# A change to a kernel

A Trainium2 kernel in raw Bass. Each change is traced through the code before it is run; then its result is given, and at the end why.

## The inputs

From the reference program:

~~~python
D_MODEL = 1024
BATCH = 1
SEQ = 512
DEPTH = 1
N_META = 16
GRID_W = 64
NA_WIN_ROWS = 8
NA_WIN_COLS = 16
NA_HEADS = 8
NA_HEAD_DIM = 64
NA_WIDTH = NA_HEADS * NA_HEAD_DIM
GLA_HEADS = 4
GLA_DK = 64
GLA_DV = 128
GLA_KW = GLA_HEADS * GLA_DK
GLA_VW = GLA_HEADS * GLA_DV
GLA_GATE_RANK = 16
GLA_GATE_TAU = 16.0
GLA_CHUNK = 64
MIX_WIDTH = NA_WIDTH + GLA_VW
IN_COLS = 3 * NA_WIDTH + 2 * GLA_KW + 2 * GLA_VW + 2 * GLA_GATE_RANK
D_FF = 2816
CONV_W = 3
RMS_EPS = 1e-6
N_HEADS = 8
HEAD_DIM = 64
ATTN_WIDTH = N_HEADS * HEAD_DIM
IDX_HEADS = 8
IDX_DIM = 64
TOPK_MAX = 256
Q_BLOCK = 128
CONV_CH = 512
CONV_WIDTH = 31
D_FF_2 = -(-8 * D_MODEL // (3 * 256)) * 256
N_MOD = 6
EPS = 1e-6
_drawn_inputs = setup_inputs
def setup_inputs(seed=0):
    out = dict(first_inputs(seed))
    for name, value in second_inputs(seed + 1).items():
        if name != "x":
            out[name + "_2"] = value
    return out
def setup_inputs(seed=0):
    import zlib
    import numpy as np
    out = dict(_drawn_inputs(seed))
    spreads = {}
    factors = {'ffn_conv_b': 3.201,
     'norm_mix_g_2': 8.0,
     'b_dw_2': 23.913,
     'conv_ln_g_2': 37.753,
     'conv_ln_b_2': 39.032,
     'norm_ffn_g_2': 8.0,
     'b_ada_2': 4.335,
     'norm_final_g_2': 7.697}
    for name, (base, spread) in spreads.items():
        noise = np.random.default_rng([zlib.crc32(name.encode()), seed]).standard_normal(out[name].shape)
        drawn = base * np.exp(spread * noise) if base else spread * noise
        out[name] = __import__('jax').numpy.asarray(drawn.astype(out[name].dtype))
    for name, factor in factors.items():
        out[name] = (out[name] * factor).astype(out[name].dtype)
    return out
~~~

## The kernel

This version passes the check below. Parts that the changes do not touch are left out, as marked.

~~~python
import numpy as np
import concourse.bass as bass
from concourse import mybir
from contextlib import ExitStack
F32 = mybir.dt.float32
F32R = mybir.dt.float32r
I32 = mybir.dt.int32
ALU = mybir.AluOpType
ACT = mybir.ActivationFunctionType
AX = mybir.AxisListType
P = 128
D = 1024
# ... lines 13 to 45 left out
UNITS = [("z", 1), ("q_gl", 2), ("k_gl", 2), ("v_gl", 4), ("q_na", 4), ("k_na", 4), ("v_na", 4),
         ("g_gl", 4), ("w_o", 8), ("ffn_in", 2 * JF), ("ffn_out", 24),
         ("u2", 8), ("qi2", 4), ("ki2", 1), ("wi2", 1), ("q2", 4), ("k2", 4), ("v2", 4),
         ("ga2", 8), ("gb2", 8), ("proj2", 8), ("out2", 8), ("ffn_in2", 2 * JF), ("ffn_out2", 24)]
# ... lines 50 to 67 left out
def build(nc, wstream, ada, hT, vecs, consts, masks, scanm, bias, up, out):
    ctx = ExitStack()
    with ctx:
# ... lines 71 to 87 left out
        ones = sb("ones", [P, P], at); at += 512
# ... lines 89 to 93 left out
        def v(name, k=0, n=1):
            return vec[:, VCOL[name] + k:VCOL[name] + k + n]
        csilu = small[:, 0:8]
# ... lines 97 to 144 left out
        sc = sb("sc", [P, 3, 2, 400], arena(QGL))
        vT = sb("vT", [P, 4, T], arena(TX))
        pt = sb("pt", [P, 2, 2, 512], arena(QGL + 9600))
        otok = sb("otok", [P, 2, 512], arena(QGL + 17792))
        osq = sb("osq", [P, 512], arena(QGL + 21888))
        yhi = sb("yhi", [P, JF, SEQ], arena(0), F32R)
        ylo = sb("ylo", [P, JF, SEQ], arena(45056), F32R)
        FB = 90112
        av = sb("av", [P, 3, FT + 4], arena(FB))
        ag = sb("ag", [P, 3, FT + 4], arena(FB + 6240))
        tv = sb("tv", [P, 3, SEQ], arena(FB + 12480))
        tg = sb("tg", [P, 3, SEQ], arena(FB + 18624))
        yf = sb("yf", [P, 3, SEQ], arena(FB + 24768))
        m1 = sb("m1", [P, KD, FT], arena(0))
        sq2 = sb("sq2", [P, 2, T], arena(FB))
        ub2 = sb("ub2", [P, 2, T], arena(FB + 4224))
        rstd2 = sb("rstd2", [P, T], arena(FB + 8448))
        m2 = sb("m2", [P, KD, SEQ], U_AT)
        ada_in = sb("ada_in", [P, ADA_RING, 1024], U_AT + 16384)
        ada_acc = sb("ada_acc", [P, NMOD * 1024], arena(FB))
        sq3 = sb("sq3", [P, 2, SEQ], arena(FB + 24768))
        rstd3 = sb("rstd3", [P, SEQ], arena(FB + 28864))
        ub3 = sb("ub3", [P, 2, SEQ], arena(0))
        z2 = sb("z2", [P, 4, CONV_W - 1 + SEQ], arena(0))
        ch = sb("ch", [P, 4, SEQ], arena(0), F32R)
        cacc = sb("cacc", [P, 4, SEQ], arena(8704))
        cl = sb("cl", [P, 4, SEQ], arena(8704), F32R)
        sgm = sb("sgm", [P, 2, SEQ], arena(16896))
        rt = sb("rt", [P, 2, SEQ], arena(16896))
        q2 = sb("q2_", [P, 4, SEQ], arena(20992))
        k2 = sb("k2_", [P, 4, SEQ], arena(29184))
        qi2 = sb("qi2_", [P, 4, SEQ], arena(37376))
        ki2 = sb("ki2_", [P, SEQ], arena(45568))
        v2 = sb("v2_", [P, 4, 512], arena(47616))
        mh = sb("mh", [P, KD, SEQ], arena(20992), F32R)
        ml = sb("ml", [P, KD, SEQ], arena(72320), F32R)
        yab = sb("yab", [P, 4, SEQ], arena(47616))
        wi2 = sb("wi2_", [P, 4, 8], arena(55808))
        sga = sb("sga", [P, KD, SEQ], arena(55936))
        sgb = [sb("sgb0", [P, 4, SEQ], arena(37376)), sb("sgb1", [P, 4, SEQ], arena(109696))]
        scb = sb("scb", [P, 1152], arena(72320))
        S2 = sb("S2", [P, 3, SEQ], arena(76928))
        pt2 = sb("pt2", [P, 2, SEQ], arena(83072))
        otok2 = sb("otok2", [P, 512], arena(87168))
        sq4 = sb("sq4", [P, 2, T], arena(76928))
        ub4 = sb("ub4", [P, 2, T], arena(81152))
        rstd4 = sb("rstd4", [P, T], arena(85376))
        dtab = sb("dtab", [P, 896], arena(89216))
        caus = sb("caus", [P, P], arena(92800))
        ah = sb("ah", [P, 4, SEQ], arena(93312), F32R)
        al = sb("al", [P, 4, SEQ], arena(101504), F32R)
        v2T = sb("v2T", [P, 4, SEQ], arena(93312))
        wi2T = sb("wi2T", [8, SEQ], arena(101504))
        lnt = sb("lnt", [P, 2, SEQ], arena(109696))
        lnr = sb("lnr", [P, SEQ], arena(113792))
        res = sb("res", [P, KD, SEQ], U_AT)
        G = ctx.enter_context(nc.psum_tensor("G", [P, 2, 2, 512], F32))
        B4 = ctx.enter_context(nc.psum_tensor("B4", [P, 4, 512], F32))
        def norm_halves(W):
            return (1, W) if W <= 512 else (2, W // 2)
        ROWS4 = [(0, META + SEQ // 2), (META + SEQ // 2, SEQ // 2)]
        NORMS = {"mix_pre": (0, T), "mix_post": (1, FT), "ffn_pre": (2, FT), "ffn_post": (3, SEQ),
                 "mix2": (4, SEQ), "ffn2": (5, SEQ), "final": (6, SEQ)}
        ADDED = ("mix_post", "ffn_post", "ffn2", "final")
        SPLITS = {"mix_pre": 0, "mix": 1, "ffn_pre": 2, "mix2": 3, "ffn2": 4}
        def ada_pieces(c):
            return range(min(NMOD * KD, 7 * c), min(NMOD * KD, 7 * (c + 1)))
        GLA_FIRST = (4, 5, 6, 7, 0, 1, 2, 3)
        def unadded(norm):
            return sum(1 for n, (r, _w) in NORMS.items() if n not in ADDED and r < NORMS[norm][0])
        def scratch(norm):
            return {"mix_pre": (sq1, ub1, rstd1), "ffn_post": (sq3, ub3, rstd3),
                    "mix2": (sq4, ub4, rstd4)}.get(norm, (sq2, ub2, rstd2))
        block = ctx.enter_context(nc.Block())
        @block.sync
# ... lines 220 to 227 stand in the diff
                sp.dma_start(raw[:, i, :], wstream[bass.ds(n, 1), :, :].rearrange("a p n -> p (a n)"))\
                    .then_inc(s[f"unit_in{i}"], 16)
            for n in range(RING):
                load_unit(n, n, None)
            sp.dma_start(ident[:, :], consts[:, 0:P]).then_inc(s["ident_in"], 16)
            sp.dma_start(scan_keep[:, :, :], scanm).then_inc(s["gla_in"], 16)
            sp.dma_start(upt[:, :], up).then_inc(s["up_in"], 16)
            sp.dma_start(gmask[:, :, :], masks).then_inc(s["gmask_in"], 16)
            sp.dma_start(biasn[:, :, :], bias).then_inc(s["bias_in"], 16)
            sp.dma_start(wmask[:, :, :], consts[:, 2 * P:2 * P + 192].rearrange("p (a w) -> p a w", a=4))\
                .then_inc(s["wmask_in"], 16)
            with sp.Fori(1, NUNIT // RING) as i:
                for r in range(RING):
                    load_unit(RING * i + r, r, RING * i + r - (RING - 1))
            for n in range(NUNIT // RING * RING, NUNIT):
                load_unit(n, n % RING, n - (RING - 1))
            for k in range(KD):
                sp.wait_ge(s["res_done"], k + 1)
                sp.dma_start(out[:, k, :], res[:, k, :]).then_inc(s["stored"], 16)
            sp.wait_ge(s["stored"], 16 * KD)
        @block.gpsimd
        def _(pool):
            pool.memset(one_col[:, :], 1.0).then_inc(s["one_col"], 1)
            pool.wait_ge(s["one_col"], 1)
            def split_unit(n, i, arrived):
                pool.wait_ge(s[f"unit_in{i}"], arrived)
                pool.tensor_tensor(whi[:, i, :], raw[:, i, :], one_col[:, 0:1].broadcast_to([P, BLK * P]),
                                   ALU.mult).then_inc(s["unit_hi"], 1)
                pool.wait_ge(s["unit_hi"], n + 1)
                pool.tensor_tensor(wlo[:, i, :], raw[:, i, :], whi[:, i, :].bitcast(F32), ALU.subtract)\
                    .then_inc(s["unit_split"], 1)
            for n in range(RING):
                split_unit(n, n, 16)
            with pool.Fori(1, NUNIT // RING) as i:
                for r in range(RING):
                    pool.wait_ge(s["unit_used"], RING * i + r - (RING - 1))
                    split_unit(RING * i + r, r, 16 * i + 16)
            for n in range(NUNIT // RING * RING, NUNIT):
                pool.wait_ge(s["unit_used"], n - (RING - 1))
                split_unit(n, n % RING, 16 * (n // RING) + 16)
        @block.tensor
        def _(pe):
            def sums(norm, between=None):
                r, W = NORMS[norm]
                nh, hw = norm_halves(W)
                if norm in ADDED:
                    pe.wait_ge(s["sq_added"], (KD - 1) * (ADDED.index(norm) + 1))
                    for x in range(nh):
                        last = pe.matmul(B4[:, x, 0:hw], ones[:, :], scratch(norm)[2][:, x * hw:(x + 1) * hw],
                                         start=True, stop=True)
                    last.then_inc(s["ss_ps"], 1)
                    return
                for k in range(KD):
                    pe.wait_ge(s["sq_done"], KD * r + k + 1)
                    for x in range(nh):
                        last = pe.matmul(B4[:, x, 0:hw], ones[:, :], scratch(norm)[0][:, k % 2, x * hw:(x + 1) * hw],
                                         start=(k == 0), stop=(k == KD - 1))
                    last.then_inc(s["sq_used"], 1)
                    if between:
                        between(k)
            def split_ready(group, k):
                pe.wait_ge(s["ulo_done"], KD * SPLITS[group] + k + 1)
            def unit_ready(n):
                pe.wait_ge(s["unit_split"], n + 1)
            def tile_free(t, at_least=2):
                pe.wait_ge(s["evac_done"], t - 1)
            def product(dst, slot, blocks, hi, lo, off, W, first=True, last=True, ready=None, halves=None):
                nh, hw = norm_halves(W)
                halves = halves or [(x * hw, hw) for x in range(nh)]
                for i, (b, k) in enumerate(blocks):
                    if ready:
                        ready(k)
                    for j, (w, u) in enumerate(((whi, hi), (whi, lo), (wlo, hi))):
                        for x, (x0, xw) in enumerate(halves):
# ... lines 302 to 313 left out
            pe.wait_ge(s["ones_in"], 16)
# ... lines 315 to 397 left out
                for par in range(2):
                    for hp in range(2):
                        hh = 2 * hp + par
                        pe.matmul(G[:, i % 2, par, hp * P:hp * P + n], vgl[0:n, i, hh * DV:(hh + 1) * DV],
                                  Amat[0:n, i % 2, (2 * par + hp) * P:(2 * par + hp) * P + n],
                                  start=True, stop=False)
                        for x, c in enumerate(chunks):
                            cn, ct = chunk_place(c)[2:]
                            for d in range(2):
                                last = pe.matmul(G[:, i % 2, par, hp * P + x * CHUNK:hp * P + x * CHUNK + cn],
                                                 S[par * DK:(par + 1) * DK, d, c, hp, :],
                                                 qdec[par * DK:(par + 1) * DK, 2 * d + hp, ct:ct + cn],
                                                 start=False, stop=(d == 1 and x == len(chunks) - 1))
                last.then_inc(s["ogl_ps"], 1)
            pe.wait_ge(s["state_done"], 4 * (NCHUNK - 1))
            gla_scores(0)
            for i in range(5):
                if i < 4:
                    gla_scores(i + 1)
                gla_values(i)
            pe.wait_ge(s["ogl_done"], 5)
            pe.wait_ge(s["amat_done"], 5)
            for hh in range(GLA_H):
                pe.wait_ge(s["gsq_done"], hh + 1)
                for x in range(2):
                    bank = B4[:, 2 * (hh % 2) + x, 0:T // 2] if hh < 2 else G[:, hh % 2, x, 0:T // 2]
                    last = pe.matmul(bank, ones[:, :], gsq[:, hh, x * (T // 2):(x + 1) * (T // 2)],
                                     start=True, stop=True)
                last.then_inc(s["gss_ps"], 1)
            def na_scores(st):
                a, hp = st // 4, st % 4
                c0, W = na_window(a)
                if st >= 2:
                    pe.wait_ge(s["na_s"], st - 1)
                else:
                    pe.wait_ge(s["gln_done"], st + 1)
                for par in range(2):
                    bank = 2 * (st % 2) + par
                    q = qna[par * DH:(par + 1) * DH, hp, META + P * a:META + P * (a + 1)]
                    pe.matmul(B4[:, bank, 0:8 * W], q,
                              kna[par * DH:(par + 1) * DH, hp, META + 8 * c0:META + 8 * (c0 + W)],
                              start=True, stop=True)
                    last = pe.matmul(B4[:, bank, 8 * W:8 * W + META], q, kna[par * DH:(par + 1) * DH, hp, 0:META],
                                     start=True, stop=True)
                last.then_inc(s["na_s_ps"], 1)
            def na_transposes(st):
                nb = na_window(st // 4)[1] // 16
                W = 16 * nb
                if st >= 1:
                    pe.wait_ge(s["na_pt0"], st)
                    pe.wait_ge(s["na_pt1"], st)
                for par in range(2):
                    pe.wait_ge(s["na_p"], 2 * st + par + 1)
                    for b in range(nb):
                        pe.transpose(G[:, 0, par, b * P:(b + 1) * P], sc[:, st % 3, par, b * P:(b + 1) * P], ident[:, :])
                    pe.transpose(G[0:META, 0, par, 384:512], sc[:, st % 3, par, 8 * W:8 * W + META], ident[:, :])\
                        .then_inc(s["na_t_ps"], 1)
            def na_values(st):
                a, hp = st // 4, st % 4
                c0, W = na_window(a)
                nb = W // 16
                for par in range(2):
                    hh = 2 * hp + par
                    pe.wait_ge(s["na_pt1" if par else "na_pt0"], st + 1)
                    if st % 4 == 0 and par == 0 and a >= 2:
                        pe.wait_ge(s["na_evac"], a - 1)
                    for b in range(nb):
                        pe.matmul(G[:, 1, a % 2, hh * DH:(hh + 1) * DH], pt[:, st % 2, par, b * P:(b + 1) * P],
                                  vna[:, c0 // 16 + b, hh * DH:(hh + 1) * DH], start=(b == 0), stop=False)
                    pe.matmul(G[:, 1, a % 2, hh * DH:(hh + 1) * DH], pt[0:META, st % 2, par, 384:512],
                              vna[0:META, 4, hh * DH:(hh + 1) * DH], start=False, stop=True)\
                        .then_inc(s["na_o_ps"], 1)
            def na_turn(a, n=P):
                bank = G[:, 1, a % 2] if a < 3 else B4[:, 3 if a == 3 else 0]
                pe.wait_ge(s["na_otok"], a + 1)
                for f in range(4):
                    last = pe.transpose(bank[:, f * P:f * P + n], otok[0:n, a % 2, f * P:(f + 1) * P], ident[0:n, 0:n])
                last.then_inc(s["na_turned"], 1)
            for st in range(21):
                if st < 16:
                    na_scores(st)
                if st == 1:
                    pe.wait_ge(s["gln_done"], 4)
                if 1 <= st <= 16:
                    na_transposes(st - 1)
                if 2 <= st <= 17:
                    na_values(st - 2)
                if st >= 8 and st % 4 == 0:
                    na_turn(st // 4 - 2)
                if st == 16:
                    pe.wait_ge(s["na_s"], 15)
                    for par in range(2):
                        for hp in range(4):
                            last = pe.matmul(B4[0:META, par, hp * META:(hp + 1) * META],
                                             qna[par * DH:(par + 1) * DH, hp, 0:META],
                                             kna[par * DH:(par + 1) * DH, hp, 0:META], start=True, stop=True)
                    last.then_inc(s["meta_s_ps"], 1)
                if st == 17:
                    pe.wait_ge(s["meta_e"], 1)
                    pe.wait_ge(s["na_s"], 16)
                    for hh in range(NA_H):
                        last = pe.transpose(B4[0:META, 2, hh * META:(hh + 1) * META],
                                            sc[0:META, 1, 0, hh * META:(hh + 1) * META], ident[0:META, 0:META])
                    last.then_inc(s["meta_t_ps"], 1)
                if st == 18:
                    pe.wait_ge(s["meta_pt"], 1)
                    pe.wait_ge(s["na_evac"], 3)
                    for hh in range(NA_H):
                        i = 4 * (hh % 2) + hh // 2
                        last = pe.matmul(G[0:META, 1, 0, hh * DH:(hh + 1) * DH], pt[0:META, 0, 0, i * META:(i + 1) * META],
                                         vna[0:META, 4, hh * DH:(hh + 1) * DH], start=True, stop=True)
                    last.then_inc(s["na_o_ps"], 1)
            na_turn(4, META)
            for i in range(8):
                fm_tile(U0["w_o"] + i, T0["w_o"] + i, FT0, FT, group="mix" if i == 0 else None, order=GLA_FIRST)
            sums("mix_post")
            sums("ffn_pre")
            def ffn_pair(name, p, x, group=None, W=FT):
                for half in range(2):
                    n = U0[name] + 2 * p + half
                    t = T0[name] + 2 * p + half
                    pe.wait_ge(s["unit_split"], n + 1)
                    pe.wait_ge(s["evac_done"], t - 1)
                    product(G[:, (T0[name] + half) % 2], (U0[name] + 2 * x + half) % RING, [(k, k) for k in range(KD)],
                            uhi, ulo, 0, W,
                            ready=(lambda k: split_ready(group, k)) if group and half == 0 else None)\
                        .then_inc(s["unit_used"], 1)
            def ffn_in(name, group, W):
                for p in range(4):
                    ffn_pair(name, p, p, group if p == 0 else None, W)
                with pe.Fori(0, (JF - 4) // 3) as i:
                    for r in range(3):
                        ffn_pair(name, 3 * i + 4 + r, 4 + r, None, W)
            def ffn_out(name):
                done = JF * (0 if name == "ffn_out" else 1)
                def two_tiles(i, ready=None):
                    for r in range(2):
                        for x in range(3):
                            pe.wait_ge(s["unit_split"], 6 * i + (U0[name] + 3 * r + x + 1))
                            if x == 0:
                                pe.wait_ge(s["evac_done"], 2 * i + (T0[name] + r - 1))
                            ks = range(BLK * x, min(BLK * (x + 1), JF))
                            product(G[:, (T0[name] + r) % 2], (U0[name] + 3 * r + x) % RING,
                                    [(k - BLK * x, k) for k in ks], yhi, ylo, 0, SEQ, first=(x == 0), last=(x == 2),
                                    ready=(lambda k: pe.wait_ge(s["ylow_done"], done + k + 1))
                                    if ready and r == 0 else None)\
                                .then_inc(s["unit_used"], 1)
                two_tiles(0, True)
                with pe.Fori(1, KD // 2) as i:
                    two_tiles(i)
            ffn_in("ffn_in", "ffn_pre", FT)
            ffn_out("ffn_out")
            sums("ffn_post")
            def modulate(first, last):
                for m in range(first, last):
                    ins = pe.matmul(B4[:, 2 if m < MOD_MIX else 3, m:m + 1], ada_acc[:, m * P:(m + 1) * P], ones[:, 0:1],
                                    start=True, stop=True)
                if last in (MOD_MIX, NMOD * KD):
# ... lines 556 to 564 left out
            for i in range(4):
                fm_tile(U0["qi2"] + i, T0["qi2"] + i, 0, SEQ)
            fm_tile(U0["ki2"], T0["ki2"], 0, SEQ)
            fm_tile(U0["wi2"], T0["wi2"], 0, SEQ)
            for name in ("q2", "k2", "v2"):
                for i in range(4):
                    fm_tile(U0[name] + i, T0[name] + i, 0, SEQ)
                    if name == "q2" and i == 1:
                        for f in range(4):
                            last = pe.transpose(B4[:, 0, 8 * f:8 * f + 8], wi2T[:, f * P:(f + 1) * P], ident[0:8, 0:8])
                        last.then_inc(s["wi2_ps"], 1)
            def gate_tile(name, i):
                fm_tile(U0[name] + i, T0[name] + i, 0, SEQ)
            gate_tile("ga2", 0)
            pe.wait_ge(s["wi2_done"], 1)
            pe.wait_ge(s["evac_done"], T0["v2"] + 4)
            for i in range(4):
                for f in range(4):
                    last = pe.transpose(B4[:, i, f * P:(f + 1) * P], v2T[:, f, i * P:(i + 1) * P], ident[:, :])
                last.then_inc(s["v2_ps"], 1)
            for e in range(24):
                b, j = 1 + e // 8, e % 8
                par = j % 2
                if e < 4:
                    pe.wait_ge(s["v2_done"], e + 1)
                else:
                    pe.wait_ge(s["relu_done"], e - 3)
                pe.matmul(B4[:, e % 4, 0:P * (b + 1)], qi2[par * 64:(par + 1) * 64, j // 2, P * b:P * (b + 1)],
                          ki2[par * 64:(par + 1) * 64, 0:P * (b + 1)], start=True, stop=True)\
                    .then_inc(s["idx_ps"], 1)
                if e % 6 == 5:
                    gate_tile("ga2", e // 6 + 1)
            pe.wait_ge(s["relu_done"], 24)
            for j in range(4):
                pe.wait_ge(s["conv31_done"], j + 1)
                last = pe.matmul(B4[:, 0, :], ones[:, :], cacc[:, j, :], start=(j == 0), stop=(j == 3))
            last.then_inc(s["ln_ps"], 1)
            gate_tile("ga2", 5)
            for j in range(4):
                pe.wait_ge(s["lnsq_done"], j + 1)
                last = pe.matmul(B4[:, 1, :], ones[:, :], lnt[:, j % 2, :], start=(j == 0), stop=(j == 3))
                last.then_inc(s["lnsq_used"], 1)
            for i in range(6, 8):
                gate_tile("ga2", i)
            def scores2(q):
                b, hh = q // 8, q % 8
                par = hh % 2
                if q >= 2:
                    pe.wait_ge(s["s2_read"], q - 1)
                elif q == 0:
                    pe.wait_ge(s["ln_read"], 1)
                    pe.wait_ge(s["lnv_read"], 1)
                pe.matmul(B4[:, q % 2, 0:P * (b + 1)], q2[par * 64:(par + 1) * 64, hh // 2, P * b:P * (b + 1)],
                          k2[par * 64:(par + 1) * 64, hh // 2, 0:P * (b + 1)], start=True, stop=True)\
                    .then_inc(s["s2_ps"], 1)
            def transposes2(q):
                b = q // 8
                pe.wait_ge(s["p2_done"], q + 1)
                if q >= 2:
                    pe.wait_ge(s["pt2_done"], q - 1)
                for c in range(b + 1):
                    last = pe.transpose(G[:, q % 2, 1, c * P:(c + 1) * P], S2[:, q % 3, c * P:(c + 1) * P], ident[:, :])
                last.then_inc(s["t2_ps"], 1)
            def values2(q):
                b, hh = q // 8, q % 8
                pe.wait_ge(s["pt2_done"], q + 1)
                if hh == 0 and b >= 2:
                    pe.wait_ge(s["al_done"], 4 * (b - 1))
                for c in range(b + 1):
                    last = pe.matmul(B4[:, 2 + b % 2, hh * 64:(hh + 1) * 64], pt2[:, q % 2, c * P:(c + 1) * P],
                                     v2[:, c, hh * 64:(hh + 1) * 64], start=(c == 0), stop=(c == b))
                last.then_inc(s["o2_ps"], 1)
            def turn2(b):
                pe.wait_ge(s["otok2_done"], b + 1)
                for f in range(4):
                    last = pe.transpose(B4[:, 2 + b % 2, f * P:(f + 1) * P], otok2[:, f * P:(f + 1) * P], ident[:, :])
                last.then_inc(s["turned2"], 1)
            for q in range(37):
                if q < 32:
                    scores2(q)
                    if q % 4 == 1:
                        gate_tile("gb2", q // 4)
                if 1 <= q <= 32:
                    transposes2(q - 1)
                if 2 <= q <= 33:
                    values2(q - 2)
                if q >= 12 and q % 8 == 4:
                    turn2(q // 8 - 1)
            for i in range(8):
                n, hi, lo = U0["proj2"] + i, (ah, ch)[i % 2], (al, cl)[i % 2]
                unit_ready(n)
                if i == 0:
                    pe.wait_ge(s["al_done"], 16)
                    pe.wait_ge(s["evac_done"], T0["proj2"])
                if i == 1:
                    pe.wait_ge(s["cl_done"], 4)
                for ct in range(2):
                    t = T0["proj2"] + 2 * i + ct
                    pe.wait_ge(s["evac_done"], t - 3)
                    last = product(G[:, t % 2, (t // 2) % 2:(t // 2) % 2 + 1], n % RING, [(4 * ct + k, k) for k in range(4)],
                                   hi, lo, 0, SEQ)
                last.then_inc(s["unit_used"], 1)
            for i in range(8):
                n, t = U0["out2"] + i, T0["out2"] + i
                unit_ready(n)
                tile_free(t)
                if i < 2:
                    pe.wait_ge(s["evac_done"], T0["out2"])
                product(G[:, t % 2], n % RING, [(k, k) for k in range(KD)], mh, ml, 0, SEQ,
                        ready=(lambda k: pe.wait_ge(s["ml_done"], k + 1)) if i == 0 else None)\
                    .then_inc(s["unit_used"], 1)
            sums("ffn2")
            ffn_in("ffn_in2", "ffn2", SEQ)
            ffn_out("ffn_out2")
            sums("final")
        @block.scalar
        def _(act):
            def ln_and_exp():
                nc.scalar.preload_act_table_set("natural_log_exp_and_others")
            def squares(norm, src, ready):
                for k in range(KD):
                    ready(k)
                    square(norm, k, src(k))
            def square(norm, k, src):
                r, W = NORMS[norm]
                if k >= 2:
                    if norm in ADDED:
                        act.wait_ge(s["sq_added"], (KD - 1) * ADDED.index(norm) + k - 1)
                    else:
                        act.wait_ge(s["sq_used"], KD * unadded(norm) + k - 1)
                act.activation(scratch(norm)[0][:, k % 2, 0:W], src, ACT.Square).then_inc(s["sq_done"], 1)
            def root(norm):
                r, W = NORMS[norm]
                nh, hw = norm_halves(W)
                rstd = scratch(norm)[2]
                if norm in ADDED:
                    act.wait_ge(s["ss_ps"], ADDED.index(norm) + 1)
                else:
                    act.wait_ge(s["sq_used"], KD * (unadded(norm) + 1))
                act.activation(rstd[:, 0:W].rearrange("p (x w) -> p x w", x=nh), B4[:, 0:nh, 0:hw], ACT.Ln,
                               bias=v("eps"), scale=1.0 / D).then_inc(s["ln_done"], 1)
                act.wait_ge(s["ln_done"], r + 1)
                act.activation(rstd[:, 0:W], rstd[:, 0:W], ACT.Exp, scale=-0.5).then_inc(s["rstd_done"], 1)
            def high(group, norm, off, shift=None):
                W = NORMS[norm][1]
                for k in range(KD):
                    act.wait_ge(s["u_done"], KD * {"mix_pre": 0, "ffn_pre": 1, "mix2": 2, "ffn2": 3}[norm] + k + 1)
                    if shift is None:
                        ins = act.activation(uhi[:, k, off:off + W], scratch(norm)[1][:, k % 2, 0:W], ACT.Copy)
                    else:
                        ins = act.activation(uhi[:, k, off:off + W], scratch(norm)[1][:, k % 2, 0:W], ACT.Identity,
                                             bias=shift(k))
                    ins.then_inc(s["uhi_done"], 1)
            def tile_ready(n):
                act.wait_ge(s["unit_used"], n + 1)
            def evac(name, i, dst, func=ACT.Copy, rows=P, W=T, **kw):
                n, t = U0[name] + i, T0[name] + i
                nh, hw = norm_halves(W)
                tile_ready(n)
                act.activation(dst.rearrange("p (x w) -> p x w", x=nh), G[0:rows, t % 2, 0:nh, 0:hw], func, **kw)\
# ... lines 725 to 734 stand in the diff
            for i in range(2):
                evac("q_gl", i, qgl[:, i, :])
            for i in range(2):
                evac("k_gl", i, kgl[:, i, :])
            def gate(j):
                b = j % 2
                act.wait_ge(s["gate_x"], j + 1)
                act.activation(te[:, b, :], tx[:, b, :], ACT.Abs).then_inc(s["act_step"], 1)
                act.wait_ge(s["act_step"], 2 * j + 1)
                act.activation(te[:, b, :], te[:, b, :], ACT.Exp, scale=-1.0).then_inc(s["act_step"], 1)
                act.wait_ge(s["act_step"], 2 * j + 2)
                act.activation(te[:, b, :], te[:, b, :], ACT.Ln, bias=1.0).then_inc(s["gate_ln"], 1)
                act.wait_ge(s["gate_b"], 2 * j + 1)
                act.activation(te[:, b, :], kend[:, j, :], ACT.Exp, scale=1.0 / 16).then_inc(s["gate_eb"], 1)
                ends = (META - 1, META + CHUNK - 1) if j < 2 else (0, META)
                act.activation(dec[:, j, 0:1], kend[:, j, ends[0]:ends[0] + 1], ACT.Exp, scale=1.0 / 16)
                act.activation(dec[:, j, 1:NCHUNK], kend[:, j, ends[1]:ends[1] + CHUNK * (NCHUNK - 2) + 1:CHUNK], ACT.Exp,
                               scale=1.0 / 16)
                act.wait_ge(s["gate_used"], 2 * j + 1)
                act.activation(te[:, b, :], kend[:, j, :], ACT.Exp, scale=-1.0 / 16).then_inc(s["gate_eb"], 1)
                act.wait_ge(s["gate_b"], 2 * j + 2)
                act.activation(tx[:, b, :], tx[:, b, :], ACT.Exp, scale=1.0 / 16).then_inc(s["gate_ed"], 1)
            ln_and_exp()
            for i in range(4):
                gate(i)
                evac("v_gl", i, vglT[:, i, :])
            def evac_columns(name, i, dst):
                t = T0[name] + i
                tile_ready(U0[name] + i)
                to = dst[:, META:T].rearrange("p (c r) -> p r c", r=GRID_R)
                act.activation(dst[:, 0:META], G[:, t % 2, 0, 0:META], ACT.Copy)
                act.activation(to[:, 0:4, :], G[:, t % 2, 0, META:META + 256].rearrange("p (r c) -> p r c", r=4), ACT.Copy)
                act.activation(to[:, 4:8, :], G[:, t % 2, 1, 0:256].rearrange("p (r c) -> p r c", r=4), ACT.Copy)\
                    .then_inc(s["evac_done"], 1)
            def vgl_evac(i):
                n = P if i < 4 else META
                act.wait_ge(s["vgl_ps"], i + 1)
                act.activation(vgl[0:n, i, :], B4[0:n, i % 4, :], ACT.Copy).then_inc(s["vgl_done"], 1)
            for i in range(4):
                evac_columns("q_na", i, qna[:, i, :])
            for i in range(4):
                evac_columns("k_na", i, kna[:, i, :])
                vgl_evac(i)
            act.wait_ge(s["kend_done"], 4)
            for i in range(4):
# ... lines 780 to 785 stand in the diff
                n = P if i < 4 else META
                act.wait_ge(s["by_token_ps"], i + 1)
                act.activation(vna[0:n, i, :], B4[0:n, i % 4, :], ACT.Copy).then_inc(s["by_token_done"], 1)
            ln_and_exp()
            for i in range(5):
                n = P if i < 4 else META
                act.wait_ge(s["by_token_ps"], i + 6)
                if i == 0:
                    act.wait_ge(s["unit_used"], U0["g_gl"] + 4)
                act.activation(kendT[0:n, i, :], B4[0:n, (i + 5) % 4, :], ACT.Copy).then_inc(s["by_token_done"], 1)
            for i in range(5):
                n, t0 = (P, META + P * i) if i < 4 else (META, 0)
                act.wait_ge(s["ogl_ps"], i + 1)
                for par in range(2):
                    ins = act.activation(oT[:, par:4:2, t0:t0 + n],
                                         G[:, i % 2, par, 0:2 * P].rearrange("p (a n) -> p a n", a=2)[:, :, 0:n], ACT.Copy)
                ins.then_inc(s["ogl_done"], 1)
            act.wait_ge(s["ogl_done"], 5)
            for hh in range(GLA_H):
                act.activation(gsq[:, hh, :], oT[:, hh, :], ACT.Square).then_inc(s["gsq_done"], 1)
            for hh in range(GLA_H):
                act.wait_ge(s["gss_ps"], hh + 1)
                src = B4[:, 2 * (hh % 2):2 * (hh % 2) + 2, 0:T // 2] if hh < 2 else G[:, hh % 2, :, 0:T // 2]
                act.activation(grs[:, hh, :].rearrange("p (x w) -> p x w", x=2), src, ACT.Ln,
                               bias=v("eps"), scale=1.0 / DV).then_inc(s["gln_done"], 1)
            act.wait_ge(s["gln_done"], 4)
            act.activation(grs[:, :, :], grs[:, :, :], ACT.Exp, scale=-0.5).then_inc(s["grs_done"], 1)
            def na_exp(st):
                a = st // 4
                W = na_window(a)[1]
                act.wait_ge(s["na_nmx"], st + 1)
                if st % 4 == 0 and a >= 2:
                    act.wait_ge(s["na_rinv"], a - 1)
                for par in range(2):
                    hh = 2 * (st % 4) + par
                    act.activation(sc[:, st % 3, par, 0:8 * W + META], sc[:, st % 3, par, 0:8 * W + META], ACT.Exp,
                                   bias=nmx[:, 2 * (st % 3) + par:2 * (st % 3) + par + 1],
                                   accum_out=row_sum[:, a % 2, hh:hh + 1]).then_inc(s["na_p"], 1)
            def na_turned(a, n=P):
                act.wait_ge(s["na_turned"], a + 1)
                bank = G[:, 1, a % 2] if a < 3 else B4[:, 3 if a == 3 else 0]
                for f in range(4):
                    if a < 4:
                        dst = onaT[:, f, META:T].rearrange("p (r c) -> p c r", r=GRID_R)[:, 16 * a:16 * a + 16, :]
                        src = bank[:, f * P:(f + 1) * P].rearrange("p (c r) -> p c r", r=GRID_R)
                    else:
                        dst, src = onaT[:, f, 0:META], bank[:, f * P:f * P + n]
                    ins = act.activation(dst, src, ACT.Copy, scale=v("na_gain", f))
                ins.then_inc(s["na_evac"], 1)
            def na_root(a, n=P):
                act.wait_ge(s["na_o_scaled"], a + 1)
                if a >= 2:
                    act.wait_ge(s["na_otok"], a - 1)
                if a >= 1:
                    act.wait_ge(s["na_ss"], a)
                act.activation(osq[0:n], otok[0:n, a % 2, :], ACT.Square, accum_out=na_ssum[0:n, a % 2:a % 2 + 1]).then_inc(s["na_ss"], 1)
                act.wait_ge(s["na_ss"], a + 1)
                act.activation(na_rstd[0:n, a % 2:a % 2 + 1], na_ssum[0:n, a % 2:a % 2 + 1], ACT.Ln, bias=vec[0:n, VCOL["eps"]:VCOL["eps"] + 1],
                               scale=1.0 / 512).then_inc(s["na_ln"], 1)
                act.wait_ge(s["na_ln"], a + 1)
                act.activation(na_rstd[0:n, a % 2:a % 2 + 1], na_rstd[0:n, a % 2:a % 2 + 1], ACT.Exp, scale=-0.5).then_inc(s["na_rstd"], 1)
            def na_pt_evac(st):
                nb = na_window(st // 4)[1] // 16
                act.wait_ge(s["na_t_ps"], 2 * st + 1)
                if st >= 2:
                    act.wait_ge(s["na_o_ps"], 2 * st - 3)
                act.activation(pt[:, st % 2, 0, 0:nb * P], G[:, 0, 0, 0:nb * P], ACT.Copy)
                act.activation(pt[0:META, st % 2, 0, 384:512], G[0:META, 0, 0, 384:512], ACT.Copy).then_inc(s["na_pt0"], 1)
            for st in range(21):
                if 1 <= st <= 16:
                    na_pt_evac(st - 1)
                if st < 16:
                    na_exp(st)
                if 6 <= st <= 18 and st % 4 == 2:
                    na_root(st // 4 - 1)
# ... lines 861 to 932 left out
            act.dma_start(dtab[:, :], consts[:, 576:576 + 896]).then_inc(s["dtab_in"], 16)
            act.dma_start(caus[:, :], consts[:, 448:576]).then_inc(s["caus_in"], 16)
# ... lines 935 to 979 left out
            for j in range(4):
# ... lines 981 to 983 left out
                act.activation(lnt[:, j % 2, :], cacc[:, j, :], ACT.Silu, bias=v("ln_b", j)).then_inc(s["silu_done"], 1)
# ... lines 985 to 1004 left out
            for q in range(37):
                if q < 32 and q % 4 == 1:
# ... lines 1007 to 1009 left out
                    evac("gb2", i, sgb[i // 4][:, i % 4, :], W=SEQ)
# ... lines 1011 to 1020 left out
            act.wait_ge(s["evac_done"], T0["gb2"] + 8)
# ... lines 1022 to 1053 left out
            def ffn2_act(p, x, early):
                if not early:
                    act.wait_ge(s["yf_done"], p + (JF - 2))
                ffn_evac("ffn_in2", p, x, 0, tv[:, x, :], ACT.Silu, W=SEQ)
# ... lines 1058 to 1067 left out
        def _(dve):
# ... lines 1069 to 1299 left out
            dve.wait_ge(s["csilu"], 1)
            for c in range(KD):
                for m in ada_pieces(c):
# ... lines 1303 to 1305 left out
                    if k == 0:
                        ins = dve.tensor_scalar(acc, ada_in[:, m % ADA_RING, :], csilu[:, k:k + 1], None, ALU.mult)
                    else:
                        dve.wait_ge(s["ada_used"], m - NMOD + 1)
                        ins = dve.scalar_tensor_tensor(acc, ada_in[:, m % ADA_RING, :], csilu[:, k:k + 1], acc,
# ... lines 1311 to 1476 left out
def layout(x):
# ... lines 1478 to 1513 left out
    onesm = np.ones((P, P), np.float32)
# ... lines 1515 to 1523 left out
    consts = np.ascontiguousarray(np.concatenate([ident, onesm, wmask.reshape(P, -1), causal, dist], 1))
    same = (p[:, None] // CHUNK) == (p[None] // CHUNK)
    masks = np.stack([same & (p[:, None] <= p[None]), same & (p[:, None] > p[None])], 1).astype(np.int32)
    keep = np.ones((P, 2, T), np.float32)
# ... lines 1528 to 1539 left out
    return {"wstream": stream, "ada": ada, "hT": h, "vecs": vecs, "consts": consts, "masks": masks,
# ... lines 1541 to 1552 left out
~~~

## The check

Each version is built for the chip and then run in the instruction-level simulator with its race detector on. The run must end, and the outputs must be finite and agree with the reference within bounds. A version can fail by a data race, a semaphore race, a deadlock, NaN or inf, wrong values, a read of memory that it has not written, or a refusal by the build. The simulator fills memory that was never written with NaN and refuses most reads of bytes that still belong to an earlier tile. The race detector takes semaphore waits and drains, with what follows from them, as order. Queue order serves between TensorE's matmuls and transposes, except in the row-tile case below; on another engine it does not order a compute instruction's write after an earlier compute instruction's read, whatever the distance. It also counts as data races, when nothing orders them, two engines on one PSUM bank and 32-partition quadrant, reads included; two matmuls from different row tiles of one tiling mode into one bank and quadrant; and two Pool instructions in which different Q7 cores both read or both write the same 16 partitions, the cores being counted from each operand's start partition. A wait on an engine's compute instruction covers its earlier compute instructions. Most reads of SBUF or PSUM bytes last written under another tensor's name are refused, padding included.

## Change 1, to the kernel above

~~~diff
--- before.py
+++ after.py
@@ -220,8 +220,9 @@
         def _(sp):
             for k in range(KD):
                 sp.dma_start(h[:, k, :], hT[:, k, :]).then_inc(s[f"h_in{k % 2}"], 16)
+                if k == 0:
+                    sp.dma_start(ones[:, :], consts[:, P:2 * P]).then_inc(s["ones_in"], 16)
             sp.dma_start(vec[:, :], vecs).then_inc(s["vec_in"], 16)
-            sp.dma_start(ones[:, :], consts[:, P:2 * P]).then_inc(s["ones_in"], 16)
             def load_unit(n, i, wait):
                 if wait is not None:
                     sp.wait_ge(s["unit_split"], wait)
@@ -725,10 +726,9 @@
                     .then_inc(s["evac_done"], 1)
             def h_here(k):
                 act.wait_ge(s[f"h_in{k % 2}"], 16 * (k // 2) + 16)
-            act.wait_ge(s["vec_in"], 16)
-            act.activation(csilu, v("c", 0, 8), ACT.Silu).then_inc(s["csilu"], 1)
             ln_and_exp()
             squares("mix_pre", lambda k: h[:, k, :], h_here)
+            act.wait_ge(s["vec_in"], 16)
             root("mix_pre")
             high("mix_pre", "mix_pre", 0)
             evac("z", 0, zT[:, :], rows=32)
@@ -780,6 +780,7 @@
                 evac_columns("v_na", i, vT[:, i, :])
                 if i == 0:
                     vgl_evac(4)
+            act.activation(csilu, v("c", 0, 8), ACT.Silu).then_inc(s["csilu"], 1)
             for i in range(4):
                 evac("g_gl", i, sg[:, i, :], ACT.Silu)
             for i in range(5):
~~~

### Trace

1. The hunks, in order.
- Hunk 1 (SP): the `ones` load moves from after the `vec` load to just after the `h[:, 0, :]` load. Touches `ones`, `ones_in`, and the issue order against `h_in0`, `h_in1`, `vec_in`.
- Hunk 2 (ACT): the wait on `vec_in` moves from the head of the stream to between `squares("mix_pre", ...)` and `root("mix_pre")`; the `csilu` activation leaves the head. Touches `vec`, `small[:, 0:8]`, `s["csilu"]`, the table set.
- Hunk 3 (ACT): the same `csilu` activation is placed after the `v_na` loop, before the `g_gl` Silu evacuations.

2. The `ones` load. It increments its own semaphore once, to 16, and PE holds `pe.wait_ge(s["ones_in"], 16)` at line 314, ahead of the printed matmuls that read `ones`. The position on the SP queue does not enter that count.

3. The `h_in` counts. `h_here(k)` waits for `16 * (k // 2) + 16` on `h_in{k % 2}`: k=0 needs h_in0 at 16, k=1 h_in1 at 16, k=4 h_in0 at 48, k=7 h_in1 at 64. The loads k=0, 2, 4, 6 all add 16 to `h_in0` and are issued with no wait between them. Can the wait at 16 be met by increments other than those of load 0? The Trainium skill, page "DMA: Bandwidth & Descriptors", states that completion is not FIFO per issuing engine, and that with two DMAs in flight on one semaphore the later one's engine completions can fill the count before the earlier one has landed. So h_in0 at 16 names no particular load.

4. What covered this before? The removed head line `act.wait_ge(s["vec_in"], 16)` stood before every `h_here`. The `vec` load is issued after all eight `h` loads on the same queue. The same page states that a DMA's semaphore increment is a strongly ordered write, landing after every earlier write of that SDMA engine. For 128-partition transfers all 16 engines take part, so `vec_in` at 16 means every `h` write and increment has landed; `v()` slices `vec[:, ...]` as a per-partition bias, which fits 128 partitions. ACT then met each `h_in` wait with both semaphores already at 64, and no later increment could pass a waiting value.

5. After the change. ACT's printed stream begins with `ln_and_exp()` and then `act.wait_ge(s["h_in0"], 16)`, with nothing ahead that orders it against the loads. Increments from k=2, 4, 6 take h_in0 through 32, 48, 64 unordered with that wait; `h_in1` at 16 is in the same state against k=3, 5, 7. The new `vec_in` wait comes only after k=7. The moved `ones` load does not help: ACT never waits on `ones_in`, and that load is issued before k=1. This is a wait that different increments can meet, and `square` then reads `h[:, 0, :]` on its strength. Any DVE waits on `h_in` would be in lines left out.

6. The moved `vec_in` wait itself. `square` takes only `src` and the scratch, no `vec` operand. The first reader is `bias=v("eps")` in `root`, directly behind the moved `act.wait_ge(s["vec_in"], 16)`. Later ACT readers, `v("c", 0, 8)` among them, are behind it too.

7. The moved `csilu`. Operands are unchanged, SBUF to SBUF on ScalarE, one increment to 1. The printed reader is the `ada_pieces` loop behind `dve.wait_ge(s["csilu"], 1)` at line 1300. Can the later increment close a cycle? The new place depends on `unit_used` for `v_na` and `vgl_ps`, early first-layer work, while the DVE wait sits some 230 lines into its stream beside `ada_acc`, whose `modulate` follows `sums("ffn_post")` on PE. No printed wait makes the `v_na` tiles depend on `ada_used`. Neighbours: `evac_columns("v_na", 3, ...)` writes `vT`, the next evac writes `sg`; neither is `small[:, 0:8]`. The other slices of `small` are left out.

8. Tables. `gate` runs under `ln_and_exp()`, then `csilu` is a Silu next to four Silu evacuations already standing there, and `ln_and_exp()` is called again after the `vna` copies, before the next Ln. The head preload now precedes `root` with only Square between.

9. Weighing. Steps 2, 6, 7 and 8 close on their waits. Steps 3 to 5 leave ACT's first wait, h_in0 at 16, on a semaphore shared by four unwaited DMAs, having lost the `vec_in` wait that stood before it. That is met at the start of the run, ahead of the read of `h` that could show as a data race. The doubt is whether the detector credits in-order completion on one queue. The forecast is a semaphore race on `h_in0`.

Verdict before the run: it fails with a semaphore race (chance of passing: 40 in 100).

### Result

The version failed with a semaphore race.

~~~text
SemaphoreRace: Activation (I-6655) waits for semaphore $100 h_in0 >= 16, which can be met by SP (I-149) (incremented it to 16) and also by SP (I-156) (incremented it to 64): on hardware the wait may pass after either.
~~~

## Trying a fix

Steps 3 to 5 found it: ACT's wait for `h_in0` at 16 (I-6655) is met by SP's I-149 or by I-156, the increment to 64. A repair must order the loads per semaphore, `h_in1` included; pacing SP keeps every count, including any in left-out lines.

~~~diff
--- before.py
+++ after.py
@@ -220,4 +220,6 @@
         def _(sp):
             for k in range(KD):
+                if k >= 2:
+                    sp.wait_ge(s[f"h_in{k % 2}"], 16 * (k // 2))
                 sp.dma_start(h[:, k, :], hT[:, k, :]).then_inc(s[f"h_in{k % 2}"], 16)
                 if k == 0:
~~~

Load k now starts only after the earlier loads on its semaphore have landed, so the later increments follow those that ACT's wait counted. The SP waits are 16, 32 and 48 on each semaphore, each met by loads already issued, so no deadlock arises. The final counts stay 64. The remaining risk is a left-out reader of `vec` or `h` that relied on the early `vec_in` wait; the move of `csilu` could also hide a fault. Chance of passing: 88 in 100.

The patched version passed the check.

The run confirms the paced loads in the simulator; it was not run on a chip. The fault is cured with more order than needed: at most two `h` loads are in flight, and the `vec` and first unit loads queue behind SP's waits. "A repair must order the loads per semaphore" is too narrow: a semaphore for each load would also serve. All hunks of the change stay, none tested alone.

## Why change 1 failed

The rule is in the Trainium skill, "DMA: Bandwidth & Descriptors": two DMAs in flight on one semaphore can fill its count before the earlier has landed. Before the change `act.wait_ge(s["vec_in"], 16)` came first, and the `vec` load is issued after all eight `h` loads; that wait is likely what covered them. A chip could be harmed too: `square` could read `h[:, 0, :]` while some of its partitions are still stale, as that page reports for one test program on trn2 (not run for this kernel).

The trace in hindsight. Steps 3 and 5 decided it, and they hold. The last sentence of step 5 leaves open DVE waits on `h_in`, which no printed line shows; the patched version leaves the increments and final counts of both semaphores as they were, so its pass does not settle whether such waits exist. Step 4 inferred the shape of `vec`, whose declaration is left out; `vec[0:n, ...]` in `na_root`, with `n=P`, bears out the 128 partitions. The earlier pass in the simulator does not settle that coverage on the chip. Step 7 rested partly on left-out DVE lines and the other slices of `small`; the patched version keeps the moved `csilu`, `ones` load and `vec_in` wait, so the check accepts them together. The doubt in step 9 is settled for this wait: the detector gave no credit for issue order among loads sharing `h_in0`.

To carry over. When a wait on a DMA semaphore moves later in an engine's stream, list the waits that now run ahead of it, and check whether any is a partial count on a semaphore fed by several DMAs in flight. Such a count names no particular load where nothing orders the later loads after the counted ones.
